# A change to a kernel

A Trainium2 kernel in Tile. Each change is traced through the code before it is run; then its result is given, and at the end why.

## The inputs

From the reference program:

~~~python
D_MODEL = 1024
BATCH = 1
SEQ = 512
DEPTH = 1
CHUNK = 64
D_MIX = D_MODEL
D_MLSTM = D_MIX // 2
N_MLSTM_HEADS = 4
DH_MLSTM = D_MLSTM // N_MLSTM_HEADS
CONV_W = 4
D_GMLP = D_MIX - D_MLSTM
N_GMLP_GROUPS = 8
DG_GMLP = D_GMLP // N_GMLP_GROUPS
GMLP_BLOCK = 128
D_IN = 4 * D_MLSTM + 2 * N_MLSTM_HEADS + 2 * D_GMLP
N_EXPERT_GROUPS = 4
EXPERTS_PER_GROUP = 8
N_EXPERTS = N_EXPERT_GROUPS * EXPERTS_PER_GROUP
TOP_K = 2
D_FF_EXPERT = 512
MOE_BLOCK = 128
EPS = 1e-6
DEPTH_2 = 2
N_MIXERS = 2
N_HGRN_LAYERS = (DEPTH_2 + 1) // 2
N_ATTN_LAYERS = DEPTH_2 // 2
HGRN_EXPAND = 128
HGRN_HEADS = D_MODEL // HGRN_EXPAND
HGRN_KEY_DIM = HGRN_EXPAND
HGRN_VAL_DIM = D_MODEL // HGRN_HEADS
HGRN_QK_WIDTH = HGRN_HEADS * HGRN_KEY_DIM
HGRN_V_WIDTH = HGRN_HEADS * HGRN_VAL_DIM
HGRN_IN_WIDTH = 2 * HGRN_QK_WIDTH + 2 * HGRN_V_WIDTH
HGRN_CHUNK = 64
ATTN_HEAD_DIM = 128
DILATED_GROUPS = ((128, 1), (512, 4), (2048, 16))
HEADS_PER_GROUP = 4
N_GROUPS = len(DILATED_GROUPS)
def setup_inputs(seed=0):
    out = dict(first_inputs(seed))
    for name, value in second_inputs(seed + 1).items():
        if name != "x":
            out[name + "_2"] = value
    return out
def setup_inputs(seed=0):
    import zlib
    import numpy as np
    out = dict(_drawn_inputs(seed))
    spreads = {}
    factors = {'b_igate': 64.0,
     'g_gmlp_v': 128.384,
     'b_spatial': 200.0,
     'b_router_group': 3.001,
     'b_router_expert': 3.042,
     'norm_mix_2': 3.174,
     'norm_ffn_2': 3.084,
     'hgrn_lb_logits_2': 2.816,
     'hgrn_out_norm_2': 4.092,
     'final_norm_2': 7.119}
    for name, (base, spread) in spreads.items():
        noise = np.random.default_rng([zlib.crc32(name.encode()), seed]).standard_normal(out[name].shape)
        drawn = base * np.exp(spread * noise) if base else spread * noise
        out[name] = __import__('jax').numpy.asarray(drawn.astype(out[name].dtype))
    for name, factor in factors.items():
        out[name] = (out[name] * factor).astype(out[name].dtype)
    return out
~~~

## The kernel

This version passes the check below. Parts that the changes do not touch are left out, as marked.

~~~python
from contextlib import ExitStack
import math
import numpy as np
import concourse.bass as bass
import concourse.tile as tile
from concourse import mybir
import concourse._compat as _compat
def _warn_once_fixed(msg, *args, **kwargs):
    pass
_compat.warn_once_per_call_stack = _warn_once_fixed
_compat.log.warn_once_per_call_stack = _warn_once_fixed
FT = mybir.dt.float32
FR = mybir.dt.float32r
BF = mybir.dt.bfloat16
I32 = mybir.dt.int32
AF = mybir.ActivationFunctionType
OP = mybir.AluOpType
AX = mybir.AxisListType
ET = mybir.EngineType
PSUM = bass.MemoryType.PSUM
EPS = 1e-6
MAGIC = float(0x5F3759DF)
def unit_list(ws):
    return [(w, u) for w in ws for u in range(2)]
class Kern:
    def __init__(s, tc, a):
        s.tc, s.nc, s.a = tc, tc.nc, a
        s.slot = 0
    def after(s, later, earlier):
        s.tc.add_manual_dep(later.ins, earlier.ins.name,
                            mybir.DependencyInfo(mybir.DependencyClass.NoSync, mybir.DependencyReason.DATA),
                            reason="issue order")
    def rsqrt(s, ss, scale, n, out=None, pool=None):
        v, sm = s.nc.vector, pool or s.small
        m = sm.tile([128, n], FT, name=f"rs_m{n}")
        v.tensor_scalar(m, ss, scale, EPS, op0=OP.mult, op1=OP.add)
        if out is None:
            y = sm.tile([128, n], FT, name=f"rs_y{n}")
# ... lines 39 to 42 left out
        t = sm.tile([128, n], FT, name=f"rs_t{n}")
# ... lines 44 to 50 left out
        return y
    def evac_split(s, H, L, src, g=None, eng=None, then=None):
        eng = eng or s.nc.vector
        if g is None:
# ... lines 55 to 64 left out
    def wload(s, src, parts=None, w=None):
# ... lines 66 to 70 left out
        if tag is None:
            w = []
            for i, nm in enumerate(("wH", "wL")):
                t = s.whl.tile([128, 1024], FR, name=nm)
# ... lines 75 to 77 left out
        else:
            pool, tag = tag
            w = pool.tile([128, 2048], FT, name="raw", tag=tag, bufs=1)
# ... lines 81 to 90 left out
    def wgain(s, src):
        pool, tag = s.slots[s.slot % len(s.slots)]
        s.slot += 1
        w = pool.tile([128, 2048], FT, name="raw", tag=tag, bufs=1)
        return s.row_bcast(w[:, 0:1024], src, 1024)
    def part(s, w, k):
        if isinstance(w, list):
            w, k = w[k // 2], k % 2
        return w[:, k * 512:(k + 1) * 512]
    def wsplit(s, w, u, g=None, eng=None, then=None):
        with s.tc.high_priority(offset=s.ahead):
            H = s.whl.tile([128, 1024], FR, name="wH", bufs=s.wbufs)
            L = s.whl.tile([128, 1024], FR, name="wL", bufs=s.wbufs)
            if g is None:
                s.evac_split(H, L, w[:, u * 1024:(u + 1) * 1024], None, eng)
            else:
                for k in range(2):
                    s.evac_split(H[:, k * 512:(k + 1) * 512], L[:, k * 512:(k + 1) * 512],
                                 w[:, u * 1024 + k * 512:u * 1024 + (k + 1) * 512], g[:, k:k + 1], eng, then)
        return H, L
    def split_x(s):
        H = s.xp.tile([128, 8, 512], FR, name="xH")
        L = s.xp.tile([128, 8, 512], FR, name="xL")
        return H, L
    def transpose_rows(s, h, i, x, halves=(0, 4)):
        nc = s.nc
        for k in halves:
            ps = s.ps.tile([128, 4, 128], FT, name="aux")
            for kk in range(4):
                nc.tensor.transpose(ps[:, kk, :], h[:, i, (k + kk) * 128:(k + kk + 1) * 128], s.ident)
            sl = (slice(None), slice(k, k + 4), slice(i * 128, (i + 1) * 128))
            r = s.evac_split(x[0][sl], x[1][sl], ps)
        return r
    def row_scales(s, h, rc, i, c=None, then=None, halves=False):
        nc = s.nc
        c = i if c is None else c
        sq = s.junk.tile([128, 1024], BF, name="junk")
        ss = s.small.tile([128, 1], FT, name="ss")
        if halves:
            s2 = s.small.tile([128, 1], FT, name="ss")
# ... lines 131 to 139 left out
    def finish(s, h, pool, gain, out):
        nc = s.nc
        split = (0, 0, 1024, 512)
        def scale(i):
            o = pool.tile([128, 1024], FT, name="o", bufs=4)
            r = s.small.tile([128, 1], FT, name="r1")
            c = split[i]
            if c:
                nc.gpsimd.tensor_mul(o[:, :c], h[:, i, :c], gain[:, :c])
            return o, r, s.row_scales(h, r, i, 0, halves=i == 3)
        def store(i, o, r, then=None):
            c, rows = split[i], slice(i * 128, (i + 1) * 128)
            if c:
                t = nc.scalar.activation(o[:, :c], o[:, :c], AF.Copy, scale=r)
                if then:
                    s.after(t, then)
                (nc.scalar if i == 3 else nc.sync).dma_start(out[rows, :c], o[:, :c])
            if c < 1024:
                nc.vector.scalar_tensor_tensor(o[:, c:], h[:, i, c:], r, gain[:, c:], op0=OP.mult, op1=OP.mult)
                nc.sync.dma_start(out[rows, c:], o[:, c:])
# ... lines 160 to 162 left out
        o3, r3, then = scale(3)
        store(2, o2, r2, then)
        store(3, o3, r3)
    def spread(s, rc, pool, then=None):
        ps = s.ps.tile([128, 4, 128], FT, name="aux")
        for i in range(4):
            t = s.nc.tensor.transpose(ps[:, i], rc[:, i:i + 1].to_broadcast([128, 128]), s.ident)
            if then:
                s.after(t, then)
        rb = pool.tile([128, 512], FT, name="rb")
        s.nc.scalar.copy(rb, ps.rearrange("p a b -> p (a b)"))
        return rb
    def norm_x(s, h):
        x = s.split_x()
        rc = s.small.tile([128, 4], FT, name="rc", bufs=2)
        with s.tc.high_priority(offset=400):
            for i in range(4):
                s.transpose_rows(h, i, x)
        for i in range(4):
            s.row_scales(h, rc, i)
        return x, rc
    def col(s, pool, src, n, name):
        t = pool.tile([128, n], FT, name=name)
        s.nc.scalar.dma_start(t, src)
        return t
    def dense(s, units, act, token_major, ks=None, blocks=False, g=None, order=None, pre=None):
        nc = s.nc
        out = []
        for _ in range(4):
            o = s.pm.tile([128, 512], FT, name="mm")
# ... lines 193 to 195 left out
        W = dict(pre or {})
        def split(ui):
            if ui not in W:
                w, u = units[ui]
                W[ui] = s.wsplit(w, u, None if g is None else g[:, 2 * ui:2 * ui + 2])
            return W[ui]
        seen = [0] * 4
        s.mms = []
        for k, j in order or [(k, j) for k in range(n) for j in range(4)]:
            H, L = split(k // 2)
# ... lines 206 to 220 left out
    def add_h(s, h, i, n, o, rc=None):
        hs = h[:, i, n * 512:(n + 1) * 512]
        with s.tc.high_priority(offset=s.evac):
            if rc is None:
                s.added = s.nc.vector.tensor_add(hs, o, hs)
            else:
                s.added = s.nc.vector.scalar_tensor_tensor(hs, o, rc[:, i:i + 1], hs, op0=OP.mult, op1=OP.add)
    def out_rows(s, h, w, act, k0=0, rc=None):
        nc = s.nc
        W = [s.wsplit(w, n) for n in range(2)]
        aH, aL = act
        for i in range(4):
            js = slice(i * 128, (i + 1) * 128)
            for n in range(2):
                o = s.pm.tile([128, 512], FT, name="mm")
                H, L = W[n]
# ... lines 237 to 241 left out
    def out_tiles(s, h, ws, act, rc=None):
        W = [[s.wsplit(w, u) for u in range(2)] for w in ws]
        aH, aL = act
        for i in range(4):
            js = slice(i * 128, (i + 1) * 128)
            for n in range(2):
                o = s.pm.tile([128, 512], FT, name="mm")
                for k in range(4):
                    H, L = W[n][k // 2]
# ... lines 251 to 254 left out
    def out_half(s, h, n, w, act, ks, rc=None, tiles=False):
        order = [(k, i) for i in range(4) for k in range(4)] if tiles else None
        o = s.dense(unit_list([w]), act, True, ks=ks, order=order)
        for i in range(4):
            s.add_h(h, i, n, o[i], rc)
    def row_bcast(s, t, src, n):
        s.nc.scalar.dma_start(t, bass.AP(tensor=src.tensor, offset=src.offset, ap=[[0, 128], [1, n]]))
        return t
    def bcast(s, pool, src, n, tag="big", bufs=3):
        t = pool.tile([128, n], FT, name="bc", tag=tag, bufs=bufs)
        return s.row_bcast(t, src, n)
def mixer(s, h, later):
# ... lines 267 to 276 left out
    rc = s.small.tile([128, 4], FT, name="rc", bufs=2)
# ... lines 278 to 281 left out
    cv = cst.tile([128, 8, 4], FT, name="cv")
    nc.scalar.dma_start(cv, a["conv"])
    wif = s.wk.tile([128, 8, 128], FT, name="wif", tag="big", bufs=2)
    nc.scalar.dma_start(wif, a["w_if"])
    bif = cst.tile([4, 2], FT, name="bif")
    nc.scalar.dma_start(bif, a["b_if"])
    gv = s.bcast(cst, a["g_gmlp_v"], 512, "gv", 1)
    gy = cst.tile([128, 8], FT, name="gy")
    nc.scalar.dma_start(gy, a["g_y"])
    bs = cst.tile([128, 8], FT, name="bs")
    nc.scalar.dma_start(bs, a["b_sp"])
    wsp = cst.tile([128, 8, 128], FT, name="wsp")
    nc.scalar.dma_start(wsp, a["w_sp"])
    sel = cst.tile([36, 4, 128], FR, name="sel")
# ... lines 296 to 298 left out
    va = cst.tile([128, 4, 4, 130], FT, name="va")
# ... lines 300 to 305 left out
    qk = cst.tile([128, 8, 512], FT, name="qk")
    xp = s.wk.tile([128, 2, 515], FT, name="xpad", tag="big", bufs=2)
    v.memset(xp[:, :, 0:3], 0.0)
    for c in range(2):
        o = s.dense(unit_list([s.wload(a["w_in"][2 * c + 2 + i]) for i in range(2)]), x, False, g=g1)
        for j in range(4):
# ... lines 312 to 314 left out
            acc = s.wk.tile([128, 512], FT, name="t2")
# ... lines 316 to 320 left out
    wH = s.whl.tile([128, 8, 128], FR, name="wH")
    wL = s.whl.tile([128, 8, 128], FR, name="wL")
    for k in range(8):
        s.evac_split(wH[:, k], wL[:, k], wif[:, k], g1[:, k:k + 1])
    gp = s.pm.tile([128, 512], FT, name="mm")
# ... lines 326 to 328 left out
    ir = cst.tile([4, 512], FT, name="ir")
    lf = cst.tile([4, 512], FT, name="lf")
# ... lines 331 to 333 left out
    so = cst.tile([128, 4, 512], FT, name="so")
# ... lines 335 to 337 left out
    ab = s.wk.tile([4, 512], FT, name="row")
    v.tensor_scalar(ab, lf, 0.0, None, op0=OP.min)
    t = s.wk.tile([4, 512], FT, name="row")
# ... lines 341 to 344 left out
    M = cst.tile([4, 512], FT, name="M")
    v.tensor_tensor_scan(M, lf, ir, 0.0, op0=OP.add, op1=OP.max)
    ones = s.wk.tile([4, 512], FT, name="row")
    v.memset(ones, 1.0)
    rowA, colB = [], cst.tile([128, 4, 4], FT, name="colB")
    pc = s.ps.tile([128, 8, 4], FT, name="aux")
    for J in range(4):
        n = 512 - 128 * J
        r = s.wk.tile([4, 512], FT, name="rowA", tag="row")[:, :n]
        v.tensor_tensor_scan(r, ones[:, :n], lf[:, 128 * J:], 0.0, op0=OP.mult, op1=OP.add)
        cb = s.wk.tile([4, 128], FT, name="cb")
        v.tensor_sub(cb, ir[:, 128 * J:128 * J + 128], r[:, 0:128])
        v.tensor_sub(r, r, M[:, 128 * J:])
        rs = cst.tile([36, n], FR, name=f"rowA{J}")
# ... lines 359 to 364 left out
    eM = cst.tile([128, 4, 4], FT, name="eM")
    nc.scalar.activation(eM, pc[:, 4:8], AF.Exp, scale=-1.0)
    z = so.rearrange("p i (h d) -> p i h d", h=4)
    nq = cst.tile([128, 4, 4], FT, name="nq")
    for hd in range(4):
        PT = []
        for J in range(4):
            n = 512 - 128 * J
            S = s.ps.tile([128, 512], FT, name="aux")
            nc.tensor.matmul(S[:, :n], qk[:, 4 + hd, 128 * J:128 * J + 128], qk[:, hd, 128 * J:], start=True, stop=True)
            R = s.ps.tile([128, 512], FT, name="aux")
            nc.tensor.matmul(R[:, :n], sel[:, hd], rowA[J], start=True, stop=True)
            E = s.wk.tile([128, 512], FT, name="t2")
# ... lines 378 to 380 left out
            pt = s.wk.tile([128, n], FT, name=f"pt{J}")
            v.scalar_tensor_tensor(pt, S[:, :n], 128.0 ** -0.5, E[:, :n], op0=OP.mult, op1=OP.mult)
            PT.append(pt)
        for I0 in (0, 2):
            N = s.ps.tile([128, 2, 130], FT, name="aux")
# ... lines 386 to 391 left out
    vg = cst.tile([128, 4, 512], FT, name="vg")
    o = s.dense(unit_list([s.wload(a["w_in"][8 + i]) for i in range(2)]), x, True, g=g1)
    vss = cst.tile([128, 4], FT, name="vss")
    for i in range(4):
        nc.scalar.activation(vg[:, i], o[i], AF.Gelu_apprx_tanh, scale=rc[:, i:i + 1])
        sq = s.wk.tile([128, 512], FT, name="t2")
# ... lines 398 to 401 left out
    u = cst.tile([128, 4, 512], FT, name="u")
# ... lines 403 to 405 left out
    aq = cst.tile([128, 4, 4], FT, name="aq")
# ... lines 407 to 410 left out
    zss = cst.tile([128, 4, 4], FT, name="zss")
    zz = so
    for i in range(4):
        sq = s.wk.tile([128, 512], FT, name="t2")
# ... lines 415 to 422 left out
    for g in range(8):
        gs = slice(g * 64, (g + 1) * 64)
        mx = s.ps.tile([128, 4, 64], FT, name="aux")
        nc.tensor.matmul(mx, wsp[:, g], vg[:, :, gs], start=True, stop=True)
        v.scalar_tensor_tensor(u[:, :, gs], mx, bs[:, g:g + 1], u[:, :, gs], op0=OP.add, op1=OP.mult)
    gss = cst.tile([128, 4, 8], FT, name="gss")
    for i in range(4):
        sq = s.wk.tile([128, 512], FT, name="t2")
# ... lines 431 to 436 left out
    def y_T(src, k0):
        for e in range(4):
            ps = s.ps.tile([128, 512], FT, name="aux")
            for i in range(4):
                nc.tensor.transpose(ps[:, i * 128:(i + 1) * 128], src[:, i, e * 128:(e + 1) * 128], s.ident)
            s.evac_split(yT[0][:, k0 + e], yT[1][:, k0 + e], ps, gy[:, k0 + e:k0 + e + 1])
    def out_part(k0):
        for n in range(2):
            s.out_half(h, n, s.wload(a["w_out"][(k0 // 4) * 2 + n]), yT, [k0, k0 + 1, k0 + 2, k0 + 3], tiles=(k0 == 4 and n == 1))
# ... lines 446 to 453 left out
    def half(cols):
        return c(w[:, cols].reshape(2, 4, 128, 512).transpose(0, 2, 1, 3).reshape(2, 128, 2048))
# ... lines 456 to 476 left out
NE, CAP, NB = 32, 64, 16
TWICE = 22
def moe_tables(s):
    nc, a, v, rt = s.nc, s.a, s.nc.vector, s.rt
    g2 = s.col(rt, a["norm2_g"], 8, "g2")
    wr = rt.tile([128, 8, 36], FT, name="wr")
    nc.scalar.dma_start(wr, a["w_rt"])
    brt = rt.tile([128, 36], FT, name="brt")
    nc.scalar.dma_start(brt, bass.AP(tensor=a["b_rt"].tensor, offset=a["b_rt"].offset, ap=[[0, 128], [1, 36]]))
    tab = rt.tile([128, 3, 128], FT, name="tab")
    nc.scalar.dma_start(tab, a["moe_tab"])
    io = rt.tile([128, 512], FT, name="io")
    nc.scalar.dma_start(io, a["iota512"])
    order = rt.tile([128, 2, 128], BF, name="order")
    starts = rt.tile([128, 32], BF, name="starts")
# ... lines 492 to 500 left out
def moe(s, h, tables, early):
    nc, a, tc = s.nc, s.a, s.tc
    v = nc.vector
    mo, wk, late, sd = s.mo, s.wk, s.late, s.sd
    g2, wr, brt, tab, io, order, starts = tables
# ... lines 506 to 508 left out
    def T(name, *shape, p=128, dt=FT):
        t = mo.tile([p, *shape], dt, name=name)
        return t
    rc = s.small.tile([128, 4], FT, name="rc", bufs=2)
    def logits(i):
        xt = late.tile([128, 8, 128], FT, name="xg", bufs=2)
        for k in (0, 4):
            ps = s.ps.tile([128, 4, 128], FT, name="aux")
# ... lines 517 to 522 left out
        lt = s.pm.tile([36, 128], FT, name="dn", bufs=4)
        for k in range(8):
            nc.tensor.matmul(lt, wr[:, k], xt[:, k], start=(k == 0), stop=(k == 7))
        lc = wk.tile([36, 128], FT, name="lc", bufs=2)
        nc.scalar.copy(lc, lt)
        pl = s.pm.tile([128, 36], FT, name="gu", bufs=2)
# ... lines 529 to 532 left out
    A = T("A", 4, 32, dt=BF)
    E = T("E", 2, 4, 32)
# ... lines 535 to 538 left out
        def maximum(x, powers, m, e, f):
            v.tensor_reduce(m[:, c], x, axis=AX.X, op=OP.max)
            v.scalar_tensor_tensor(e, x, m[:, c], powers, op0=OP.is_equal, op1=OP.mult, accum_out=sm[:, f, c])
        def first(out, e, f, op):
            v.tensor_scalar(out, e, 2.0, sm[:, f, c], op0=OP.mult, op1=op)
# ... lines 544 to 556 left out
    eg, pg, d, q = T("eg", 4, 4), T("pg", 4), T("d", 4), T("q", 4)
    def weigh(i, then):
        c = slice(i, i + 1)
        s.after(v.tensor_sub(eg[:, i], gl[:, i], gm[:, c].to_broadcast([128, 4])), then)
        nc.scalar.activation(eg[:, i], eg[:, i], AF.Exp, accum_out=pg[:, c])
        v.tensor_sub(d[:, c], m2[:, c], m1[:, c])
        nc.scalar.activation(d[:, c], d[:, c], AF.Exp)
        nc.scalar.copy(sd[:, i, 0:1], rc[:, c])
        first = T("first", 32)
        v.scalar_tensor_tensor(first, E[:, 0, i], 1.0, eid, op0=OP.mult, op1=OP.mult, accum_out=sd[:, i, 2:3])
        v.scalar_tensor_tensor(q[:, c], d[:, c], 1.0, pg[:, c], op0=OP.add, op1=OP.mult)
        v.reciprocal(q[:, c], q[:, c])
        v.tensor_mul(sd[:, i, 4:5], q[:, c], d[:, c])
        v.tensor_sub(sd[:, i, 3:4], q[:, c], sd[:, i, 4:5])
    rank = T("rank", 5, 32)
    slot, sq = T("slot", 2, 4), T("sq", 5, 2, 4)
    xs = [T(f"xs{i}", 1024) for i in range(2)]
    for x in xs:
        nc.gpsimd.memset(x, 0.0)
    def onehots():
        return wk.tile([128, 4, 128], FT, name="oh", bufs=1)
    oh = onehots()
    def place(i):
        p = s.pm.tile([128, 2, 32], FT, name="dn", bufs=4)
# ... lines 581 to 588 left out
        for e in range(2):
            r = v.scalar_tensor_tensor(oh[:, i, 64 * e:64 * e + 64], io[:, 0:64], rank[:, i, e:e + 1],
                                       A[:, i, e:e + 1].to_broadcast([128, 64]), op0=OP.is_equal, op1=OP.mult)
        return r
    def side_of(oh):
        ps = s.pm.tile([128, 16], FT, name="dn", bufs=4)
        for i in range(4):
            nc.tensor.matmul(ps, oh[:, i], sd[:, i], start=(i == 0), stop=(i == 3))
        k = wk.tile([128, 16], FT, name="kept", bufs=3)
        nc.scalar.copy(k, ps)
        return k
    def at_slots(sl, cols, n):
        oh = onehots()
        for i in range(4):
            for j in range(0, 128, n):
                o = oh[:, i, j:j + n]
                v.tensor_scalar(o, cols, sl[:, 0, i:i + 1], None, op0=OP.is_equal)
                v.scalar_tensor_tensor(o, cols, sl[:, 1, i:i + 1], o, op0=OP.is_equal, op1=OP.add)
        return oh
    def prepare(p):
        side = side_of(at_slots(sq[:, p // 4], io[:, 128 * (p % 4):128 * (p % 4) + 128], 128))
        at = wk.tile([128, 1], I32, name="at", bufs=2)
        v.tensor_scalar(at, side[:, 5:6], 1024.0, None, op0=OP.add)
        nc.gpsimd.indirect_dma_start(xs[p % 2], None, s.rows, bass.IndirectOffsetOnAxis(ap=at, axis=0),
                                     bounds_check=511, oob_is_err=False)
        return side
    def warm(n):
        pw = s.pm.tile([128, 512], FT, name="dn", bufs=4)
        for i in range(n):
            nc.tensor.matmul(pw, s.ident, io, start=True, stop=True)
    for i in range(4):
        nc.scalar.dma_start(s.rows[i * 128:(i + 1) * 128], h[:, i])
        with tc.high_priority(offset=(400, 400, 0, 400)[i]):
# ... lines 622 to 627 left out
    def first_pair():
        xg = late.tile([128, 8, 128], FT, name="xg", bufs=2)
        pss = []
        for k in (0, 4):
            ps = s.ps.tile([128, 4, 128], FT, name="aux")
            for kk in range(4):
                for i in range(4):
                    nc.tensor.matmul(ps[:, kk], h[:, i, (k + kk) * 128:(k + kk + 1) * 128], oh[:, i],
                                     start=(i == 0), stop=(i == 3))
            pss.append(ps)
        return xg, pss, side_of(oh)
    def slots(last):
        cn = rank[:, 4]
# ... lines 641 to 645 left out
        mv, by = T("mv", 32), T("by", 1)
# ... lines 647 to 651 left out
        past = wk.tile([128, 32, 512 // CAP - 1], FT, name="past", tag="pq", bufs=1)
# ... lines 653 to 664 left out
        v.tensor_scalar(base, mv, float(CAP), None, op0=OP.mult)
        v.scalar_tensor_tensor(d1, d1, float((NE + NB - 1) * CAP), base, op0=OP.add, op1=OP.subtract)
        x, t1, t2 = rank[:, 0:4], l1, T("t2", 4, 32)
        def wide(y):
            return y[:, None].to_broadcast([128, 4, 32])
        v.scalar_tensor_tensor(t1, x, float(CAP), wide(d1), op0=OP.is_ge, op1=OP.mult)
# ... lines 671 to 674 left out
        q = wk.tile([128, 2, 4, 32], FT, name="pq", tag="pq", bufs=1)
        v.tensor_mul(q, E, t1[:, None].to_broadcast([128, 2, 4, 32]))
        f = wk.tile([128, 2, 4], FT, name="pf", bufs=1)
# ... lines 678 to 686 left out
        b1 = late.tile([128, NB, 32], FT, name="b1", tag="ot", bufs=2)
        b2 = late.tile([128, NB, 32], FT, name="b2", tag="ot", bufs=2)
        bb = row[:, 100:100 + NB, None].to_broadcast([128, NB, 32])
        s.after(v.tensor_tensor(b1, ob[:, None, :].to_broadcast([128, NB, 32]), bb, op=OP.is_le), last)
        s.after(v.tensor_tensor(b2, oe[:, None, :].to_broadcast([128, NB, 32]), bb, op=OP.is_gt), last)
        v.tensor_mul(b1, b1, b2)
        v.tensor_tensor(b1, b1, eid[:, None, :].to_broadcast([128, NB, 32]), op=OP.mult)
# ... lines 694 to 700 left out
    def aside(side, m, e):
        ax = wk.tile([128, 3], FT, name="ax", bufs=3)
        v.tensor_copy(ax[:m, 0:2], side[:m, 0:2])
        v.scalar_tensor_tensor(ax[:m, 2:3], side[:m, 2:3], e, side[:m, 3:4], op0=OP.is_equal, op1=OP.mult)
        v.tensor_add(ax[:m, 2:3], ax[:m, 2:3], side[:m, 4:5])
        return ax
    def gains(xg, k, ps, m):
        return v.tensor_tensor(xg[:, k:k + 4, :m], ps[:, :, :m], g2[:, k:k + 4, None].to_broadcast([128, 4, m]), op=OP.mult)
    def turn(x, side, e):
        xg = late.tile([128, 8, 128], FT, name="xg", bufs=2)
        for k in (0, 4):
            ps = s.ps.tile([128, 4, 128], FT, name="aux")
            for kk in range(4):
                nc.tensor.transpose(ps[:, kk], x[:, (k + kk) * 128:(k + kk + 1) * 128], s.ident)
            gains(xg, k, ps, 128)
        return xg, aside(side, 128, e)
    def turn_over(sl, e):
        side = side_of(at_slots(sl, io[:, 0:CAP], CAP))
        at = wk.tile([128, 1], I32, name="at", bufs=2)
        v.scalar_tensor_tensor(at, side[:, 5:6], 2.0, tab[:, 1, 110:111], op0=OP.mult, op1=OP.add)
        x = wk.tile([128, 512], FT, name="xo", tag="pq", bufs=1)
        nc.gpsimd.memset(x, 0.0)
        nc.gpsimd.indirect_dma_start(x, None, s.rows.rearrange("t (b n) -> (t b) n", b=2),
                                     bass.IndirectOffsetOnAxis(ap=at, axis=0), bounds_check=1023, oob_is_err=False)
        xg = late.tile([128, 8, 128], FT, name="xg", bufs=2)
        ps = s.ps.tile([128, 4, 128], FT, name="aux")
        for k in range(4):
            nc.tensor.transpose(ps[:, k], x[:, k * 128:(k + 1) * 128], s.ident)
        for b in range(2):
            gains(xg, 4 * b, ps[:, :, 64 * b:], CAP)
        return xg, aside(side, CAP, e)
    def hidden(pg_, pu, ax, m, between=None):
        sg = wk.tile([128, 512], FT, name="sg", bufs=1)
        nc.scalar.activation(sg[:m], pg_, AF.Silu, scale=ax[:m, 0:1])
        v.scalar_tensor_tensor(sg[:m], pu, ax[:m, 0:1], sg[:m], op0=OP.mult, op1=OP.mult)
        if between:
            between()
        pt = s.ps.tile([128, 4, 128], FT, name="aux")
        for f in range(4):
            nc.tensor.transpose(pt[:, f, :m], sg[:m, f * 128:(f + 1) * 128], s.ident[:m, :m])
        hT = late.tile([128, 4, 128], FT, name="hT", bufs=1)
        nc.scalar.copy(hT[:, :, :m], pt[:, :, :m])
        ot = late.tile([128, 512], FR, name="ot", bufs=2)
        v.tensor_scalar(ot[:m], io[:m], ax[:m, 1:2], None, op0=OP.is_equal)
        return hT, ot
    def weighted(y, ax, m):
        yH = late.tile([128, 512], FR, name="yH", bufs=2)
        yL = late.tile([128, 512], FR, name="yL", bufs=2)
        s.evac_split(yH[:m], yL[:m], y, ax[:m, 2:3])
        return yH, yL
    def scatter(n, y, ot, m, then=None):
        for i in range(4):
            pc = s.pm.tile([128, 512], FT, name="dn", bufs=4)
            for k, r in enumerate(y):
                t = nc.tensor.matmul(pc, ot[:m, i * 128:(i + 1) * 128], r[:m], start=(k == 0), stop=(k == 1))
                if then:
                    s.after(t, then)
            s.add_h(h, i, n, pc)
    pending = []
    def flush():
        for f in pending:
            f()
        pending.clear()
    def gate_up():
        return [s.pm.tile([128, 512], FT, name="gu", bufs=2) for _ in range(2)]
    def mlp(xg, ax, W, extra=None, then=None):
        gu, gx, room = gate_up(), [None, None], extra and fold_pair(False)
        def part(w, hf, k):
            return s.part(W[0][w][hf], k)
        for w in range(2):
            for k in range(8):
                for b, ww in enumerate(W):
                    nc.tensor.matmul(gu[w][64 * b:64 * b + 64], xg[:, k, 64 * b:64 * b + 64],
                                     s.part(ww[w][k // 4], k % 4), start=(k == 0), stop=(k == 7))
            if extra:
                gx[w] = half_sums(extra[0], part, w, room[w])
        hT, ot = hidden(*gu, ax, 128, flush)
        r = then and then()
        y = []
        for n in range(2):
            pd = s.pm.tile([128, 512], FT, name="dn", bufs=4)
            for f in range(4):
                for b, ww in enumerate(W):
                    m = nc.tensor.matmul(pd[64 * b:64 * b + 64], hT[:, f, 64 * b:64 * b + 64], s.part(ww[2][n], f),
                                         start=(f == 0), stop=(f == 3))
            y.append(weighted(pd, ax, 128))
        pending.append(lambda: [scatter(n, y[n], ot, 128, m) for n in range(2)])
        if extra:
            rest(gx, extra[1], part)
        return r
    def fold_pair(inner):
        if inner:
            return [late.tile([64, 512], FT, name="fold", tag="ot", bufs=2) for _ in range(2)]
        return [s.junk.tile([64, 512], FT, name="fold", tag="junk"), wk.tile([64, 512], FT, name="fold", tag="pq", bufs=1)]
    def fold(ps, t):
        nc.scalar.copy(t, ps[64:128])
        v.tensor_add(t, ps[0:64], t)
        return t
    def half_sums(xg, part, w, t):
        ps = s.pm.tile([128, 512], FT, name="dn", bufs=4)
        for k in range(4):
            for b in range(2):
                nc.tensor.matmul(ps[64 * b:64 * b + 64], xg[:, k + 4 * b, :CAP], part(w, b, k),
                                 start=(k == 0), stop=(k == 3))
        return fold(ps, t)
    def rest(gu, ax, part, inner=False):
        hT, ot = hidden(*gu, ax, CAP, flush)
        room = fold_pair(inner)
        for n in range(2):
            pd = s.pm.tile([128, 512], FT, name="dn", bufs=4)
            for f in range(2):
                for b in range(2):
                    nc.tensor.matmul(pd[64 * b:64 * b + 64], hT[:, f + 2 * b, :CAP], part(2, n, f + 2 * b),
                                     start=(f == 0), stop=(f == 1))
            scatter(n, weighted(fold(pd, room[n]), ax, CAP), ot, CAP)
    def loads(E2):
        W = [([None] * 2, [None] * 2, [None] * 2) for _ in range(2)]
        def load(w, hf, b, e):
            src = a[("w_gate", "w_up", "w_down")[w]][bass.ds(e, 1), hf].rearrange("a p n -> p (a n)")
            W[b][w][hf] = s.wload(src)
        return W, [lambda w=w, hf=hf, b=b, e=e: load(w, hf, b, e)
                   for w in range(3) for hf in range(2) for b, e in enumerate(E2)]
    def overflow_block(it):
        hot = wk.tile([128, NB], FT, name="hot", bufs=1)
        eb = wk.tile([128, 1], FT, name="eb", bufs=1)
        v.scalar_tensor_tensor(hot, row[:, 100:100 + NB], count, ef, op0=OP.is_equal, op1=OP.mult, accum_out=eb)
        v.tensor_scalar(count, count, 1.0, None, op0=OP.add)
        now = wk.tile([128, 2, 4], FT, name="now", bufs=1)
        v.tensor_copy(now, slot)
        v.tensor_scalar(slot, slot, -float(CAP), None, op0=OP.add)
        e = nc.values_load(ei[0:1, bass.ds(it, 1)], engines=(ET.SP,), min_val=0, max_val=NE - 1,
                           skip_runtime_bounds_check_because=why)
        xo, ao = turn_over(now, eb[0:CAP])
        pieces = []
        def part(w, hf, k):
            t = late.tile([128, 512], FR, name="piece", tag=("yH", "yL")[len(pieces) % 2], bufs=2)
            t = t.bitcast(FT)
            pieces.append(t)
            src = a[("w_gate", "w_up", "w_down")[w]][bass.ds(e, 1), hf].rearrange("a p n -> p (a n)")
            nc.sync.dma_start(t, src[:, k * 512:(k + 1) * 512])
            return t
        room = fold_pair(True)
        rest([half_sums(xo, part, w, room[w]) for w in range(2)], ao, part, True)
    def expert(j):
        return nc.values_load(ei[0:1, j:j + 1], engines=(ET.SP,), min_val=0, max_val=NE - 1,
                              skip_runtime_bounds_check_because=why)
    why = "sums of one-hots over the experts"
    ahead = len(s.slots) - 12
    W, ls = loads((0, 1))
# ... lines 850 to 852 left out
    for l in ls[:ahead]:
        l()
    xg, pss, side = first_pair()
    for k, ps in enumerate(pss):
        last = gains(xg, 4 * k, ps, 128)
    ei, ef, places, pairs = slots(last)
    count = T("count", 1)
    v.memset(count, 0.0)
    cur = xg, aside(side, 128, pairs[:, 0:1])
    side = prepare(1)
    extra = nx = None
    for p in range(16):
        if p == 15:
# ... lines 866 to 869 left out
        if p == 1:
            W = W1
# ... lines 872 to 882 left out
        def then():
            if p == 15:
                return None, None
            r = turn(xs[(p + 1) % 2], side, pairs[:, p + 1:p + 2])
            x = turn_over(sq[:, 4], places[0:CAP, TWICE:TWICE + 1]) if 2 * p + 2 == TWICE else None
            return r + (prepare(p + 2) if p < 14 else None,), x
        cur, x = mlp(*cur, W, extra, then)
        if p < 15:
            cur, side = cur[:2], cur[2]
        extra = x
    early()
    flush()
def pack_moe(I):
# ... lines 896 to 910 left out
    t[:, 1, 36:64] = 1
    t[:, 1, 100:105] = (0, 512, 1024, 1536, (NE + NB) * CAP)
    t[:, 1, 110] = 2048 + np.arange(128) // 64
    t[:, 1, 64 + TWICE] = 1
    t[:, 2] = np.triu(np.ones((128, 128)), 1)
    d["moe_tab"] = t
    d["iota512"] = np.tile(np.arange(512, dtype=np.float32), (128, 1))
    return d
def ffn(s, h, gain, w_in, w_dn):
# ... lines 920 to 922 left out
    def up_chunk(c):
        H = s.hp.tile([128, 4, 512], FR, name="hidH", bufs=2)
        L = s.hp.tile([128, 4, 512], FR, name="hidL", bufs=2)
        n = 4 if c < 5 else 2
        sg = s.hp.tile([128, 4, 512], FT, name="sg", bufs=2)
# ... lines 928 to 939 left out
    def down_chunk(c, hid):
        if c == 4:
            whl, s.whl, s.wbufs = s.whl, s.hp, 4
            s.out_tiles(h, [s.wload(w_dn[2 * c + n]) for n in range(2)], hid, rc)
            s.whl, s.wbufs = whl, 3
        elif c < 5:
            for n in range(2):
                s.out_half(h, n, s.wload(w_dn[2 * c + n]), hid, range(4), rc)
        else:
            s.out_rows(h, s.wload(w_dn[10]), hid, 0, rc)
    prev = None
    for c in (5, 0, 1, 2, 3, 4):
        cur = up_chunk(c)
# ... lines 953 to 956 left out
def between(s, h, gbc):
    x = s.split_x()
    first = None
    with s.tc.high_priority(offset=400):
# ... lines 961 to 966 left out
    r1 = s.small.tile([128, 4], FT, name="rc", bufs=2)
    r2 = s.small.tile([128, 4], FT, name="rc", bufs=2)
    for i in range(4):
        s.row_scales(h, r1, i, then=first)
# ... lines 971 to 975 left out
def hgrn(s, h, gain, x, rc):
    nc, v, a = s.nc, s.nc.vector, s.a
    cst, wk, hp = s.hc, s.wk, s.hp
    lt = cst.tile([128, 3, 8], FT, name="lt")
    nc.scalar.dma_start(lt, a["lb"])
    lm = cst.tile([128, 8], FT, name="lm")
# ... lines 982 to 985 left out
    ls = cst.tile([128, 8], FT, name="ls")
    v.tensor_add(ls, lt[:, 1], lt[:, 2])
    oml = cst.tile([128, 8], FT, name="oml")
    v.tensor_add(lm, ls, lt[:, 0])
    v.reciprocal(lm, lm)
    lb = cst.tile([128, 8], FT, name="lb")
    v.tensor_mul(lb, lt[:, 0], lm)
    v.tensor_mul(oml, ls, lm)
    og = cst.tile([128, 1], FT, name="og")
    nc.scalar.dma_start(og, a["hgrn_og"])
    cm = cst.tile([128, 512], FT, name="cm")
    nc.scalar.dma_start(cm, a["chunk_mask"])
    lvm = cst.tile([128, 5, 64], I32, name="lvm")
    nc.scalar.dma_start(lvm.bitcast(FT), a["level_mask"])
    dg = cst.tile([128, 64], FT, name="dg")
    nc.scalar.dma_start(dg, a["diag64"])
    pairs, npair = [], [0]
    for i in range(4):
        t = cst.tile([128, 4, 128], FT, name=f"pair{i}")
        nc.gpsimd.memset(t[64:128, :, 0:64], 0.0)
        pairs.append(t)
    def load(c):
        return [s.wload(a["hgrn_w"][2 * c + i]) for i in range(2)]
    def features(u):
# ... lines 1010 to 1019 left out
        for j in range(2):
            col = slice(2 * u + j, 2 * u + j + 1)
            b = hp.tile([128, 512], FT, name="b", bufs=4)
            with s.tc.high_priority(offset=s.evac):
                v.tensor_mul(b, o[2 + j], rb)
            kt = hp.tile([128, 512], FT, name="key", bufs=3)
# ... lines 1026 to 1029 left out
        for j in range(2):
            q = hp.tile([128, 512], FT, name="qs", bufs=4)
# ... lines 1032 to 1035 left out
        for j in range(2):
            col = slice(2 * u + j, 2 * u + j + 1)
            q, kt, _, b = hd[j]
            t = wk.tile([128, 512], FT, name="t2", bufs=s.t2)
            nc.scalar.activation(t, b, AF.Ln, bias=lb[:, col], scale=oml[:, col])
            v.tensor_tensor_scan(b, cm, t, 0.0, op0=OP.mult, op1=OP.add)
            ck = hp.tile([128, 512], FT, name="ck", bufs=3)
# ... lines 1043 to 1046 left out
    def values(u):
        o = s.dense(unit_list(load(2 * u + 1)), x, True, g=gain)
        vt = hp.tile([128, 4, 256], FT, name="vt", bufs=2)
        gs = hp.tile([128, 4, 256], FT, name="gs", bufs=2)
        for i in range(4):
            nc.scalar.activation(vt[:, i], o[i][:, 0:256], AF.Copy, scale=rc[:, i:i + 1])
        for i in range(4):
            nc.scalar.activation(gs[:, i], o[i][:, 256:512], AF.Silu, scale=rc[:, i:i + 1])
        return vt, gs
    def scores(q, k, ck, b):
        A = hp.tile([128, 4, 64], FT, name="A", bufs=2)
        P = pairs[npair[0] % 4]
        npair[0] += 1
        def products(ps, kk, qq):
            for c in range(4):
                for p in range(2):
                    cs = slice(c * 128 + 64 * p, c * 128 + 64 * p + 64)
                    nc.tensor.matmul(ps[64 * p:64 * p + 64, c], kk[:, cs], qq[:, cs], start=True, stop=True)
        ps = s.ps.tile([128, 4, 64], FT, name="aux")
        products(ps, k, q)
        v.tensor_mul(A, ps, dg[:, None, :].to_broadcast([128, 4, 64]))
        for lv, w in enumerate((1, 2, 4, 8, 16, 32, 64)):
            n = 256 // w
            def V(t):
                return t.rearrange("p (n u w) -> p n u w", u=2, w=w)
            D = wk.tile([128, 512], FT, name="D", tag="t2", bufs=s.t2)
# ... lines 1073 to 1077 left out
            ps = s.ps.tile([128, 4, 64], FT, name="aux")
# ... lines 1079 to 1098 left out
        eT = s.small.tile([128, 2], FT, name="eT")
        nc.scalar.activation(eT, b3[:, 1:3, 127], AF.Exp)
        K = wk.tile([128, 6, 128], FT, name="K", bufs=1)
# ... lines 1102 to 1107 left out
        Q = wk.tile([128, 384], FT, name="Q", tag="t2", bufs=s.t2)
        nc.scalar.activation(Q, b[:, 128:512], AF.Exp)
        v.tensor_mul(Q, Q, q[:, 128:512])
        C = hp.tile([128, 6, 128], FT, name="C", bufs=4)
        for p0 in (0, 3):
            ps = s.ps.tile([128, 3, 128], FT, name="aux")
            for p in range(3):
                I = ((1, 2, 3), (2, 3, 3))[p0 // 3][p]
# ... lines 1116 to 1119 left out
    def read(j, ABC, vt, gs, ss):
        P, C = ABC
        hs = slice(j * 128, (j + 1) * 128)
        po = s.ps.tile([128, 4, 128], FT, name="aux")
        for I in range(4):
# ... lines 1125 to 1128 left out
        y = hp.tile([128, 4, 128], FT, name="y", bufs=2)
        v.tensor_mul(y, po, gs[:, :, hs])
        sq = s.junk.tile([128, 4, 128], BF, name="sq", tag="junk")
# ... lines 1132 to 1134 left out
    def finish(Y):
        yT = hp.tile([128, 2, 512], FR, name="hyH", bufs=2), hp.tile([128, 2, 512], FR, name="hyL", bufs=2)
        for j in range(2):
            ps = s.ps.tile([128, 4, 128], FT, name="aux")
            for i in range(4):
                nc.tensor.transpose(ps[:, i], Y[j][:, i], s.ident)
            s.evac_split(yT[0][:, j], yT[1][:, j], ps.rearrange("p a b -> p (a b)"), og[:, 0:1])
        return yT
    def out(u, yT):
        s.out_rows(h, s.wload(a["hgrn_wo"][u]), yT)
    Y, yT, rb = [], [], None
    for u in range(4):
        hd = features(u)
        S = [scores(*hd[j]) for j in range(2)]
# ... lines 1149 to 1151 left out
        ss = hp.tile([128, 8], FT, name="ss8", bufs=1)
# ... lines 1153 to 1158 left out
def attn(s, h, gain, x, rc):
# ... lines 1160 to 1163 left out
    cs = cst.tile([128, 2, 512], FT, name="cs")
    nc.scalar.dma_start(cs, a["rope"])
    am = cst.tile([128, 4, 128], FT, name="am")
    nc.scalar.dma_start(am, a["attn_mask"])
    sel = cst.tile([36, 4, 128], FR, name="sel")
# ... lines 1169 to 1171 left out
    rp = cst.tile([128, 4], FT, name="rp")
    pt = s.ps.tile([128, 4, 128], FT, name="aux")
# ... lines 1174 to 1176 left out
    def rope(ps, dst):
        t = wk.tile([128, 512], FT, name="t2", bufs=s.t2)
        nc.scalar.copy(t[0:64], ps[64:128])
        nc.scalar.copy(t[64:128], ps[0:64])
        v.tensor_mul(dst, ps, cs[:, 0])
        v.tensor_mul(t, t, cs[:, 1])
        v.tensor_add(dst, dst, t)
    PT = {}
    mx = cst.tile([128, 3, 4, 4], FT, name="mx")
    ls = cst.tile([128, 3, 4, 4], FT, name="ls")
    def weigh(g, j, q, k):
        nk = 2 if g == 0 else 1
        S = wk.tile([128, 4, nk, 128], FT, name="S", tag="big" if g == 0 else "t2", bufs=2 if g == 0 else s.t2)
        if g == 0:
            for n0 in (0, 2):
                ps = s.ps.tile([128, 2, 2, 128], FT, name="aux")
# ... lines 1193 to 1201 left out
        else:
            ps = s.ps.tile([128, 4, 128], FT, name="aux")
# ... lines 1204 to 1214 left out
        nm = s.small.tile([128, 4], FT, name="nm")
# ... lines 1216 to 1221 left out
    def turn(g, j, S):
        nk = 2 if g == 0 else 1
        for e in range(nk):
            ps = s.ps.tile([128, 4, 128], FT, name="aux")
            n0 = 1 if (nk == 2 and e == 0) else 0
            for n in range(n0, 4):
                nc.tensor.transpose(ps[:, n], S[:, n, e], s.ident)
            t = hp.tile([128, 4, 128], FT, name="PT", tag="s2", bufs=s.s2)
            nc.scalar.copy(t[:, n0:], ps[:, n0:])
            PT[g, j, e] = t
    for g in range(3):
        qk = []
        for kind in range(2):
            i0 = (kind * 3 + g) * 2
            o = s.dense(unit_list([s.wload(a["attn_w"][i0 + i]) for i in range(2)]), x, False, g=gain)
            for j in range(4):
                t = hp.tile([128, 512], FT, name="qk", tag="s2", bufs=s.s2)
# ... lines 1239 to 1242 left out
        for j in range(5):
            S = weigh(g, j, qk[j], qk[4 + j]) if j < 4 else None
# ... lines 1245 to 1248 left out
    for st, src in (("m", mx), ("l", ls)):
        for g in range(3):
            ps = s.ps.tile([128, 512], FT, name="aux")
            for n in range(4):
                nc.tensor.transpose(ps[0:4, n * 128:(n + 1) * 128], src[:, g, n], s.ident)
            t = hp.tile([4, 512], FT, name="row", tag="s2", bufs=s.s2)
# ... lines 1255 to 1259 left out
    M = hp.tile([4, 512], FT, name="rowM", tag="s2", bufs=s.s2)
# ... lines 1261 to 1269 left out
    for g in range(3):
        v.tensor_mul(rows["m", g], rows["m", g], M)
        t = hp.tile([36, 512], FR, name="row", tag="s2", bufs=s.s2)
# ... lines 1273 to 1275 left out
    V = []
    for g in range(3):
# ... lines 1278 to 1281 left out
        for i in range(4):
            t = hp.tile([128, 512], FT, name="vt", tag="s2", bufs=s.s2)
# ... lines 1284 to 1286 left out
    for g in range(3):
# ... lines 1288 to 1290 left out
        elif g == 2:
            oT = hp.tile([128, 4, 512], FR, name="oH"), hp.tile([128, 4, 512], FR, name="oL")
        g0 = 4 if g == 1 else 0
        for j in range(4):
            pb = s.ps.tile([128, 512], FT, name="aux")
            nc.tensor.matmul(pb, sel[:, j], rows["w", g], start=True, stop=True)
            bc = wk.tile([128, 512], FT, name="t2", bufs=s.t2)
            nc.scalar.copy(bc, pb)
            po = s.ps.tile([128, 4, 128], FT, name="aux")
# ... lines 1300 to 1318 left out
    def half(w):
        return w.reshape(2, 4, 128, 512).transpose(0, 2, 1, 3).reshape(2, 128, 2048)
    def out(w):
        return w.reshape(4, 128, 2, 512).transpose(2, 1, 0, 3).reshape(2, 128, 2048)
    def rows(w):
        return w.reshape(2, 128, 2, 512).transpose(1, 2, 0, 3).reshape(1, 128, 2048)
# ... lines 1325 to 1332 left out
        ps = []
# ... lines 1334 to 1337 left out
        ps = [out(wd[512 * q:512 * q + 512]) for q in range(5)]
# ... lines 1339 to 1370 left out
def build(tc, a, out):
# ... lines 1372 to 1376 left out
    with ExitStack() as top:
        def pool(c, name, bufs=1, **kw):
            return c.enter_context(tc.tile_pool(name=name, bufs=bufs, reuse_waits="tile", **kw))
# ... lines 1380 to 1385 left out
        h = cst.tile([128, 4, 1024], FT, name="h")
        s.sd = cst.tile([128, 4, 16], FT, name="sd")
        dram = pool(top, "dram", space=bass.MemoryType.DRAM)
        s.rows = dram.tile([512, 1024], FT, name="rows")
        s.ident = cst.tile([128, 128], FT, name="ident")
        nc.scalar.dma_start(s.ident, a["ident"])
        gn = cst.tile([128, 5, 8], FT, name="gn")
        def tables():
            nc.scalar.dma_start(gn, a["norms"])
            nc.vector.tensor_mul(gn[:, 0], gn[:, 0], gn[:, 4])
            return moe_tables(s)
        with ExitStack() as c1:
# ... lines 1398 to 1404 left out
            with ExitStack() as c:
# ... lines 1406 to 1412 left out
                def early():
                    s.slots, s.slot = own, 0
                    parts = [[], []]
                    s.first = [s.wload(a["hgrn_w"][0], parts)]
                    for p in parts:
                        nc.sync.dma_start(*p[0])
                    s.first.append(s.wload(a["hgrn_w"][1]))
                    s.gbc = s.wgain(a["final_g"])
                    s.pre = {}
                    presplit(0)
                def presplit(i, then=None):
                    s.ahead = 0
                    s.pre[i] = s.wsplit(*unit_list(s.first)[i], gn[:, 0, 2 * i:2 * i + 2], None if i else nc.gpsimd, then)
                    s.ahead = 300
                s.presplit = presplit
                moe(s, h, rt[0], early)
        s.slots = own
        s.slot = 0
# ... lines 1431 to 1448 left out
def pack(inputs):
    I = {k: np.asarray(v) for k, v in inputs.items()}
    d = {"x": np.ascontiguousarray(I["x"][0]), "ident": np.eye(128, dtype=np.float32)}
    d.update(pack_mixer(I))
    d.update(pack_moe(I))
    d.update(pack_blk2(I))
    return d
def kernel(**inputs):
# ... lines 1457 to 1460 left out
    for name, x in pack(inputs).items():
        x = np.ascontiguousarray(x)
        arrays[f"in_{name}_dram"] = x
        args[name] = nc.dram_tensor(f"in_{name}_dram", x.shape, mybir.dt.from_np(x.dtype), kind="ExternalInput").ap()
    out = nc.dram_tensor("out_0_dram", (512, 1024), FT, kind="ExternalOutput").ap()
# ... lines 1466 to 1470 left out
~~~

## The check

Each version is built for the chip and then run in the instruction-level simulator with its race detector on. The run must end, and the outputs must be finite and agree with the reference within bounds. A version can fail by a data race, a semaphore race, a deadlock, NaN or inf, wrong values, a read of memory that it has not written, or a refusal by the build. The simulator fills memory that was never written with NaN and refuses most reads of bytes that still belong to an earlier tile. Tile gives a tile its slot at its first write; tiles of one tag take their slots in the order in which the code first writes them, while other ready work may be reordered; a deadlock over slots is found when the kernel is built.

## Change 1, to the kernel above

~~~diff
--- before.py
+++ after.py
@@ -590,10 +590,13 @@
             r = v.scalar_tensor_tensor(oh[:, i, 64 * e:64 * e + 64], io[:, 0:64], rank[:, i, e:e + 1],
                                        A[:, i, e:e + 1].to_broadcast([128, 64]), op0=OP.is_equal, op1=OP.mult)
         return r
-    def side_of(oh):
+    def side_of(oh, then=None):
         ps = s.pm.tile([128, 16], FT, name="dn", bufs=4)
         for i in range(4):
-            nc.tensor.matmul(ps, oh[:, i], sd[:, i], start=(i == 0), stop=(i == 3))
+            t = nc.tensor.matmul(ps, oh[:, i], sd[:, i], start=(i == 0), stop=(i == 3))
+            if then:
+                s.after(t, then)
+        s.sided = t
         k = wk.tile([128, 16], FT, name="kept", bufs=3)
         nc.scalar.copy(k, ps)
         return k
@@ -605,8 +608,10 @@
                 v.tensor_scalar(o, cols, sl[:, 0, i:i + 1], None, op0=OP.is_equal)
                 v.scalar_tensor_tensor(o, cols, sl[:, 1, i:i + 1], o, op0=OP.is_equal, op1=OP.add)
         return oh
-    def prepare(p):
-        side = side_of(at_slots(sq[:, p // 4], io[:, 128 * (p % 4):128 * (p % 4) + 128], 128))
+    def in_pair(p):
+        return at_slots(sq[:, p // 4], io[:, 128 * (p % 4):128 * (p % 4) + 128], 128)
+    def prepare(p, oh, then):
+        side = side_of(oh, then)
         at = wk.tile([128, 1], I32, name="at", bufs=2)
         v.tensor_scalar(at, side[:, 5:6], 1024.0, None, op0=OP.add)
         nc.gpsimd.indirect_dma_start(xs[p % 2], None, s.rows, bass.IndirectOffsetOnAxis(ap=at, axis=0),
@@ -711,7 +716,7 @@
         for k in (0, 4):
             ps = s.ps.tile([128, 4, 128], FT, name="aux")
             for kk in range(4):
-                nc.tensor.transpose(ps[:, kk], x[:, (k + kk) * 128:(k + kk + 1) * 128], s.ident)
+                s.turned = nc.tensor.transpose(ps[:, kk], x[:, (k + kk) * 128:(k + kk + 1) * 128], s.ident)
             gains(xg, k, ps, 128)
         return xg, aside(side, 128, e)
     def turn_over(sl, e):
@@ -763,19 +768,22 @@
         pending.clear()
     def gate_up():
         return [s.pm.tile([128, 512], FT, name="gu", bufs=2) for _ in range(2)]
-    def mlp(xg, ax, W, extra=None, then=None):
+    def mlp(xg, ax, W, extra, then, midway):
         gu, gx, room = gate_up(), [None, None], extra and fold_pair(False)
         def part(w, hf, k):
             return s.part(W[0][w][hf], k)
         for w in range(2):
             for k in range(8):
                 for b, ww in enumerate(W):
-                    nc.tensor.matmul(gu[w][64 * b:64 * b + 64], xg[:, k, 64 * b:64 * b + 64],
-                                     s.part(ww[w][k // 4], k % 4), start=(k == 0), stop=(k == 7))
+                    t = nc.tensor.matmul(gu[w][64 * b:64 * b + 64], xg[:, k, 64 * b:64 * b + 64],
+                                         s.part(ww[w][k // 4], k % 4), start=(k == 0), stop=(k == 7))
+                if (w, k) == (1, 3):
+                    midway(t)
             if extra:
                 gx[w] = half_sums(extra[0], part, w, room[w])
         hT, ot = hidden(*gu, ax, 128, flush)
-        r = then and then()
+        s.sided = None
+        r = then()
         y = []
         for n in range(2):
             pd = s.pm.tile([128, 512], FT, name="dn", bufs=4)
@@ -783,6 +791,8 @@
                 for b, ww in enumerate(W):
                     m = nc.tensor.matmul(pd[64 * b:64 * b + 64], hT[:, f, 64 * b:64 * b + 64], s.part(ww[2][n], f),
                                          start=(f == 0), stop=(f == 3))
+                    if s.sided and not n and not f:
+                        s.after(m, s.sided)
             y.append(weighted(pd, ax, 128))
         pending.append(lambda: [scatter(n, y[n], ot, 128, m) for n in range(2)])
         if extra:
@@ -859,7 +869,8 @@
     count = T("count", 1)
     v.memset(count, 0.0)
     cur = xg, aside(side, 128, pairs[:, 0:1])
-    side = prepare(1)
+    oh = in_pair(1)
+    side = None
     extra = nx = None
     for p in range(16):
         if p == 15:
@@ -880,13 +891,19 @@
             nrem = nc.values_load(ei[0:1, NB:NB + 1], min_val=0, max_val=NB - 1, skip_runtime_bounds_check_because=why)
             with tc.For_i(0, nrem, 1) as it:
                 overflow_block(it)
+        if 0 < p < 14:
+            oh = in_pair(p + 2)
         def then():
             if p == 15:
                 return None, None
             r = turn(xs[(p + 1) % 2], side, pairs[:, p + 1:p + 2])
             x = turn_over(sq[:, 4], places[0:CAP, TWICE:TWICE + 1]) if 2 * p + 2 == TWICE else None
-            return r + (prepare(p + 2) if p < 14 else None,), x
-        cur, x = mlp(*cur, W, extra, then)
+            return r + (prepare(p + 2, oh if p else in_pair(2), s.turned) if p < 14 else None,), x
+        def midway(t):
+            nonlocal side
+            if not p:
+                side = prepare(1, oh, t)
+        cur, x = mlp(*cur, W, extra, then, midway)
         if p < 15:
             cur, side = cur[:2], cur[2]
         extra = x
~~~

### Trace

1. The diff, hunk by hunk.
 - `side_of` takes `then`, adds order edges on its four matmuls (PSUM tag "dn", 4 bufs) and stores the last one in `s.sided`.
 - `in_pair(p)` now holds the `at_slots` call (tag "oh", 1 buf). `prepare` takes the finished `oh` and `then`.
 - `turn` records its last transpose in `s.turned`.
 - `mlp` calls `midway(t)` after (w, k) = (1, 3), resets `s.sided`, and ties the first down matmuls to `s.sided`.
 - Before the loop, `prepare(1)` becomes `oh = in_pair(1)` and `side = None`.
 - In the loop, `if 0 < p < 14: oh = in_pair(p + 2)` comes ahead of `mlp`. `then` passes that `oh` to `prepare`, and `midway` prepares pair 1 at p = 0.

2. Names and values at p = 0. `side` is None when the loop starts. Its first reader is `turn(xs[1], side, ...)` inside `then`, which runs after the w loop of `mlp`. At w = 1, k = 3 the loop calls `midway(t)`, and `if not p: side = prepare(1, oh, t)` assigns through `nonlocal side`. So `side` is set before `turn` reads it. `t` is the last of the two b matmuls, so it is bound.

3. The gather for pair 1. `prepare(1)` writes `xs[1]` by indirect DMA, and `turn(xs[1], ...)` then reads it. The tile framework tracks that dependency from the tile accesses. The index columns are unchanged: p // 4 = 0 and io[:, 128:256] for pair 1. The move costs time at most.

4. Is a matmul of `side_of` in the middle of the open `gu[1]` group a hazard? The group's tile has tag "gu" and `side_of` writes a "dn" tile; two live PSUM tiles do not share a bank. The Trainium skill, PSUM page, limits what a start flag clears to the bank and quadrants that its own matmul writes. The `gu[1]` bits therefore survive, and k = 4..7 keep adding.

5. New order edges. `s.after(t, then)` names PE instructions on both sides: `then` is either a gate/up matmul or `s.turned`, both traced earlier. `s.after(m, s.sided)` runs from an earlier PE matmul to a later one. All of these edges point forward in code order and do not form a cycle alone. At p = 14 and p = 15 no `prepare` runs, `s.sided` stays None, and the edge is skipped. At p = 15 `then` returns `(None, None)`, which unpacks as before.

6. The single "oh" buffer, first trips. The pre-loop sequence is: `oh` from `place`, read by `first_pair`; then `in_pair(1)`. At p = 0 `prepare(1, oh, t)` reads that tile in `midway`. `in_pair(2)` is evaluated as an argument only after that, in `then`. So the tile of pair 1 has all its readers traced before pair 2's tile is first written. At p = 1, `oh = in_pair(3)` is written ahead of `mlp`, waits for the reads of `prepare(2)` from p = 0, and is read by `prepare(3, ...)` in `then`. Nothing else takes "oh" in between on that trip in the printed code. That closes for p = 1.

7. The overflow loop also calls `turn_over`, hence `at_slots` and `onehots`. The condition on its trip is among the left out lines 872 to 882. It stands above `if 0 < p < 14`, so for p > 0 the tile of the previous trip has already been read. For p = 0 the tile of pair 1 would still be waiting; the deciding line is left out, so nothing is concluded from it.

8. A middle trip with the other user of "oh". `then` contains `x = turn_over(sq[:, 4], places[0:CAP, TWICE:TWICE + 1]) if 2 * p + 2 == TWICE else None`. With `TWICE = 22` this is true at p = 10. On that trip `0 < 10 < 14` holds, so the code order is:
 - a: `oh = in_pair(12)`, which writes tile O1 into the only "oh" slot;
 - b: the gate/up matmuls, `hidden` and `turn(xs[1], ...)`;
 - c: `turn_over`, whose `at_slots(sl, io[:, 0:CAP], CAP)` makes O2, same tag, `bufs=1`;
 - d: `side_of` of `turn_over`, reading O2 into a "dn" tile D1, then "kept" tile K1;
 - e: `prepare(12, oh, s.turned)`, whose `side_of` reads O1 into "dn" tile D2, then "kept" K2.

9. Does O2 get its slot? O2's first write is `v.tensor_scalar(o, cols, ...)` in c. The one slot belongs to O1 until every accessor of O1 is done, and O1's readers are the four matmuls of e. Could e run ahead of c and d? O1 is ready and the `s.turned` edge is met by b, so its data would allow it. However, e's first matmul is the first write of D2. D1 and D2 share tag "dn" and tiles of one tag are first written in code order, so D2 waits behind D1. D1's first write is the matmul in d that reads `oh[:, 0]` of O2.

10. Following the circle: O2's first write needs O1 released; O1's release needs the matmuls that write D2; D2's first write must follow D1's; D1's first write reads O2. Four "dn" buffers do not help, since order within the tag and not the count binds. "kept" with 3 bufs adds the same order between K1 and K2. Nothing breaks the circle.

11. Was this circle there before? Earlier, `prepare(12)` built its own one-hots after `turn_over` had returned, so each "oh" tile had its readers before the next tile's first write. The change holds O1 across c, and only on trip p = 10. The p = 0 trip was treated specially by calling `in_pair(2)` late; p = 10 has no such treatment.

12. Remaining places. `turn_over` also sets `s.sided`, which `prepare(12)` overwrites; harmless. `turn_over` calls `side_of` without `then`, and the default None is handled. Operands of the moved instructions are the same tiles and dtypes as before, so engine rules are unaffected. No new tile size appears.

13. Weighing. The p = 10 circle does not depend on timing or input: the loop is Python-unrolled, and the four relations of step 10 are fixed by printed lines. It would be met when slots are assigned at the build, before any simulated value exists. No race or wrong value found stands ahead of it. The forecast is a deadlock over the single "oh" slot, found while building.

Verdict before the run: it deadlocks (chance of passing: 3 in 100).

### Result

The version deadlocked.

~~~text
DeadlockException: Deadlock detected!
Tile oh_4214 (needed by I-4215, InstTensorScalarPtr from kernel.py::608) is waiting for a slot of tag 'oh' (without tag= or offset=, a tile's tag is its name) of pool 'wk2' (bufs=1); all of that tag's slots are held by oh_4110.
Tile raw_4601 (needed by I-4602, InstDMACopy from kernel.py::89) is waiting for a slot of tag 'm9' of pool 'raw2' (bufs=1); all of that tag's slots are held by raw_4098.
If the tiles on a line above must be live at the same time, raise bufs= for their tag or give some of them another tag.
  line 1483, in kernel: with tile.TileContext(nc) as tc:
~~~

## Trying a fix

Steps 8 to 10 found it. oh_4110, holding the one 'oh' slot, is pair 12's tile; oh_4214, refused at line 608, is `turn_over`'s. The m9 line likely follows from the blocked matmuls. Pair 12's one-hots must follow `turn_over`, as pair 2's already do.

~~~diff
--- before.py
+++ after.py
@@ -892,5 +892,5 @@
             with tc.For_i(0, nrem, 1) as it:
                 overflow_block(it)
-        if 0 < p < 14:
+        if 0 < p < 14 and 2 * p + 2 != TWICE:
             oh = in_pair(p + 2)
         def then():
@@ -899,5 +899,5 @@
             r = turn(xs[(p + 1) % 2], side, pairs[:, p + 1:p + 2])
             x = turn_over(sq[:, 4], places[0:CAP, TWICE:TWICE + 1]) if 2 * p + 2 == TWICE else None
-            return r + (prepare(p + 2, oh if p else in_pair(2), s.turned) if p < 14 else None,), x
+            return r + (prepare(p + 2, oh if p and 2 * p + 2 != TWICE else in_pair(p + 2), s.turned) if p < 14 else None,), x
         def midway(t):
             nonlocal side
~~~

At p = 10 the argument `in_pair(12)` is evaluated after `turn_over`, whose tile then has all its readers before the next "oh" write. Every other trip keeps its order, and no tile or byte is added. The first down matmuls of p = 10 now wait for one-hots built late, but those depend on nothing later. A raw-slot circle of its own behind the m9 line is the remaining risk, as its lines are partly left out; it looks small. Chance of passing: 90 in 100.

The patched version passed the check.

The pass confirms that building pair 12's one-hots after `turn_over` removes the deadlock, and the 'm9' wait with it. The patched version was not run on a chip. The patch cures the fault and gives up, at p = 10 only, the one-hots built ahead of `mlp`. A second "oh" buffer would be another place to mend, if space allows. Line 608 stands in `at_slots`, which `in_pair` and `turn_over` share, and the message names no trip. That oh_4110 is pair 12's tile and oh_4214 is `turn_over`'s comes from the trace; the pass of a patch that changes the p = 10 trip alone bears it out. The try's words "as pair 2's already do" are loose: pair 2's one-hots are built inside `then`, but `then` calls no `turn_over` at p = 0.

## Why change 1 failed

The deciding rule is the stated one: tiles of one tag are first written in code order, and a slot is free only after its tile's last use. With `bufs=1`, pair 12's "oh" tile needs all its readers placed before `turn_over` first writes its own. The "dn" order rests on the same rule, not on the message. Before the change `prepare` built and read its one-hots in one call, after `turn_over` had returned.

On a chip. The build stops while the instructions are being ordered, so no program exists and nothing reaches a chip.

The trace in hindsight. The forecast was right. Steps 8 to 10 decided it, and they hold. Step 7 rested on left-out lines about the overflow loop at p = 0 and rightly concluded nothing; the patch leaves the p = 0 trip as it was, and the patched version met no deadlock there. Its pass also settles the doubts over `side`, the `gu[1]` group and the order edges as far as this check goes. The wait on 'm9' was not foreseen, but it went away with the "oh" circle and needed no patch of its own.

To carry over. When a tile is built earlier than its readers, list every call traced in between, conditional ones on single trips included, and count the tiles of the same tag that they first write. If the tag has too few buffers for these beside the tile that is held (with `bufs=1`, one such tile is enough), check whether the readers can run ahead, or are held by the order of another tag.
